# A change to a kernel

A Trainium2 kernel in Tile. Each change is traced through the code before it is run; then its result is given, and at the end why.

## The inputs

From the reference program:

~~~python
D_MODEL = 1024
BATCH = 1
SEQ = 1024
DEPTH = 1
GRID_W = 64
CTX_LEN = 256
HEAD_DIM = 64
NA_HEADS = 8
NA_WIDTH = NA_HEADS * HEAD_DIM
NA_WIN_H = 8
NA_WIN_W = 16
HY_WIDTH = D_MODEL // 2
HY_ORDER = 2
HY_SHORT = 3
HY_EMB = 33
HY_BANDS = (HY_EMB - 1) // 2
HY_FFN = 64
HY_FAST_DECAY = 0.3
HY_SLOW_DECAY = 1.5
HY_TARGET = 1e-2
HY_FILTER_SCALE = 0.008
HY_PROJ = (HY_ORDER + 1) * HY_WIDTH
FFN_HIDDEN = -(-(8 * D_MODEL) // (3 * 256)) * 256
N_MOD = 6
ROPE_THETA = 10000.0
RMS_EPS = 1e-6
NEG_INF = -1e30
IN_SPLITS = (NA_WIDTH, 2 * NA_WIDTH, 3 * NA_WIDTH, 3 * NA_WIDTH + HY_WIDTH,
             3 * NA_WIDTH + 2 * HY_WIDTH, 3 * NA_WIDTH + HY_PROJ, 3 * NA_WIDTH + HY_PROJ + D_MODEL)
IN_WIDTH = 3 * NA_WIDTH + HY_PROJ + 2 * D_MODEL
kernel_name = 'hybrid_na_hyena_dit_block'
_drawn_inputs = setup_inputs
def setup_inputs(seed: int = 0) -> dict:
    key = jax.random.key(seed)
    ks = jax.random.split(key, 32)
    f32 = jnp.float32
    def nrm(k, shape, scale):
        return jax.random.normal(k, shape, f32) * scale
    return {
        'x': nrm(ks[0], (BATCH, SEQ, D_MODEL), 1.0),
        'c': nrm(ks[1], (BATCH, D_MODEL), 1.0),
        'ctx': nrm(ks[2], (BATCH, CTX_LEN, D_MODEL), 1.0),
        'c_ctx': nrm(ks[3], (D_MODEL,), 1.0),
        'w_ada': nrm(ks[4], (DEPTH, D_MODEL, N_MOD * D_MODEL), D_MODEL ** -0.5),
        'b_ada': nrm(ks[5], (DEPTH, N_MOD * D_MODEL), 0.02),
        'norm1_g': 1.0 + nrm(ks[6], (DEPTH, D_MODEL), 0.02),
        'norm2_g': 1.0 + nrm(ks[7], (DEPTH, D_MODEL), 0.02),
        'w_in': nrm(ks[8], (DEPTH, D_MODEL, IN_WIDTH), D_MODEL ** -0.5),
        'na_rpb': nrm(ks[9], (DEPTH, NA_HEADS, 2 * NA_WIN_H - 1, 2 * NA_WIN_W - 1), 0.1),
        'hy_conv_w': nrm(ks[10], (DEPTH, HY_SHORT, HY_PROJ), HY_SHORT ** -0.5),
        'hy_conv_b': nrm(ks[11], (DEPTH, HY_PROJ), 0.02),
        'hy_ffn_w1': nrm(ks[12], (DEPTH, HY_EMB, HY_FFN), HY_EMB ** -0.5),
        'hy_ffn_b1': nrm(ks[13], (DEPTH, HY_FFN), 0.1),
        'hy_ffn_w2': nrm(ks[14], (DEPTH, HY_FFN, HY_FFN), HY_FFN ** -0.5),
        'hy_ffn_b2': nrm(ks[15], (DEPTH, HY_FFN), 0.1),
        'hy_sin_freq': 1.0 + nrm(ks[16], (DEPTH, HY_FFN), 0.05),
        'hy_ffn_w3': nrm(ks[17], (DEPTH, HY_FFN, 2 * HY_ORDER * HY_WIDTH), HY_FILTER_SCALE),
        'hy_bias': nrm(ks[18], (DEPTH, HY_ORDER, HY_WIDTH), 0.2),
        'w_na_o': nrm(ks[19], (DEPTH, NA_WIDTH, D_MODEL), NA_WIDTH ** -0.5),
        'w_hy_o': nrm(ks[20], (DEPTH, HY_WIDTH, D_MODEL), HY_WIDTH ** -0.5),
        'w_out': nrm(ks[21], (DEPTH, D_MODEL, D_MODEL), D_MODEL ** -0.5),
        'ffn_w1': nrm(ks[22], (DEPTH, D_MODEL, FFN_HIDDEN), D_MODEL ** -0.5),
        'ffn_w3': nrm(ks[23], (DEPTH, D_MODEL, FFN_HIDDEN), D_MODEL ** -0.5),
        'ffn_w2': nrm(ks[24], (DEPTH, FFN_HIDDEN, D_MODEL), FFN_HIDDEN ** -0.5),
        'final_g': 1.0 + nrm(ks[25], (D_MODEL,), 0.02),
    }
def setup_inputs(seed=0):
    import zlib
    import numpy as np
    out = dict(_drawn_inputs(seed))
    spreads = {}
    factors = {'norm1_g': 3.081, 'norm2_g': 6.051, 'na_rpb': 8.0, 'final_g': 2.835}
    for name, (base, spread) in spreads.items():
        noise = np.random.default_rng([zlib.crc32(name.encode()), seed]).standard_normal(out[name].shape)
        drawn = base * np.exp(spread * noise) if base else spread * noise
        out[name] = __import__('jax').numpy.asarray(drawn.astype(out[name].dtype))
    for name, factor in factors.items():
        out[name] = (out[name] * factor).astype(out[name].dtype)
    return out
~~~

## The kernel

This version passes the check below. Parts that the changes do not touch are left out, as marked.

~~~python
import math
from contextlib import ExitStack
import numpy as np
import concourse.bass as bass
import concourse.tile as tile
from concourse import mybir
from concourse.masks import make_identity
F32 = mybir.dt.float32
F32R = mybir.dt.float32r
AF = mybir.ActivationFunctionType
ALU = mybir.AluOpType
AX = mybir.AxisListType
PSUM = bass.MemoryType.PSUM
DRAM = bass.MemoryType.DRAM
P = 128
D = 1024
# ... lines 17 to 22 stand in the diff
S2 = math.sqrt(0.5)
RPB_FRONT = 144
RPB_LEN = 784
RPB_LOW = 95
RPB_WIN = 528
CBASE = (0, 8, 24, 32)
COFF = (15, 7, 7, -1)
TWO_PI = 2.0 * math.pi
C1 = 6.28125
C2 = TWO_PI - C1
MAGIC = 12582912.0
PI_LO = float(np.nextafter(np.float32(math.pi), np.float32(0)))
if PI_LO > math.pi:
    PI_LO = float(np.nextafter(np.float32(PI_LO), np.float32(0)))
def _constants():
    f32 = np.float32
# ... lines 39 to 41 left out
    fwd = np.zeros((4, P, 2, 3, P), f32)
    inv = np.zeros((4, P, 2, 3, P), f32)
    for ci, ks in enumerate(CLASSES):
        for j, kk in enumerate(ks):
# ... lines 46 to 49 left out
            fwd[ci, :, j, 0], fwd[ci, :, j, 1], fwd[ci, :, j, 2] = c, s, -s
            inv[ci, :, j, 0], inv[ci, :, j, 1], inv[ci, :, j, 2] = c.T, -s.T, s.T
    out["dft_f"], out["dft_i"] = fwd, inv
    L = T
# ... lines 54 to 59 left out
    out["feat"] = np.ascontiguousarray(np.concatenate([z.T, z[rev].T], 0))
    lo, hi = math.log(1e-2) / 1.5, math.log(1e-2) / 0.3
    deltas = np.abs(np.linspace(lo, hi, 512, dtype=f32))
    dec = np.exp((-t[:, None] * deltas[None, :]).astype(np.float64)).astype(f32) * f32(2.0 ** -10)
    drev = dec[rev].copy()
    drev[0] = 0.0
    both = np.stack([dec, drev], 1).reshape(4, 2, P, 2, 2, 256)
    out["decay"] = np.ascontiguousarray(both.transpose(4, 0, 3, 2, 1, 5)).reshape(2, 4, 2, P, 512)
    tok = np.arange(T)
    rows, cols = (tok // 64).astype(f32), (tok % 64).astype(f32)
    invf = (f32(10000.0) ** (-np.arange(16, dtype=f32) / f32(16))).astype(f32)
    cs, sn = np.zeros((P, T), f32), np.zeros((P, T), f32)
# ... lines 72 to 76 left out
    blk = lambda t: t.reshape(P, 2, 8, 4, 16).transpose(0, 1, 3, 2, 4).reshape(P, T)
# ... lines 78 to 83 left out
    for rb in range(2):
        for r in range(8):
            st = min(max(8 * rb + r - 4, 0), 8) - 4 * rb
            for k in range(12):
                if not st <= k < st + 8:
                    tab[r, 4 * rb:4 * rb + 4, k, :] = NEG
        for cb in range(4):
            for q in range(16):
                st = min(max(16 * cb + q - 8, 0), 48) - CBASE[cb]
                for k in range(32):
                    if not st <= k < st + 16:
# ... lines 95 to 98 left out
def _layout(i):
# ... lines 100 to 104 left out
    out["cc"] = C(np.stack([A("c")[0].reshape(8, P).T, A("c_ctx").reshape(8, P).T], -1))
# ... lines 106 to 108 left out
    out["ng"] = C(np.stack([A("norm1_g")[0].reshape(8, P).T, A("norm2_g")[0].reshape(8, P).T], 1))
# ... lines 110 to 124 left out
    for n, s in (("w_na_o", "wna"), ("w_hy_o", "why")):
        out[s] = C(A(n)[0].reshape(4, P, 8, P).transpose(2, 1, 0, 3)).reshape(8, P, 512)
    out["wout"] = C(A("w_out")[0].reshape(8, P, D))
    for n, s in (("ffn_w1", "w1"), ("ffn_w3", "w3")):
        out[s] = C(A(n)[0].reshape(8, P, NH, P).transpose(2, 1, 0, 3)).reshape(NH, P, D)
    out["w2"] = C(A("ffn_w2")[0].reshape(NH, P, D))
    out["fg"] = C(A("final_g")[None])
    return out
def _merged(*gens):
    live = [[g, n, 0] for g, n in gens]
    while live:
        live.sort(key=lambda e: (e[2] + 0.5) / e[1])
        e = live[0]
        try:
            n = next(e[0])
# ... lines 140 to 147 stand in the diff
class Block:
    def __init__(self, tc, a, out, dump=None):
        self.tc, self.nc, self.a, self.out = tc, tc.nc, a, out
        self.ready = {}
    def split(self, hi, lo, src):
        self.nc.scalar.copy(hi, src)
        self.nc.vector.tensor_sub(lo, src, hi.bitcast(F32))
    def weights(self, pool, src, n=D, tag="w"):
        nc = self.nc
        raw = pool.tile([P, D], F32, tag=tag + "r", name=tag + "r")[:, :n]
        nc.sync.dma_start(raw, src)
        hi = pool.tile([P, D], F32R, tag=tag + "h", name=tag + "h")[:, :n]
        lo = pool.tile([P, D], F32R, tag=tag + "l", name=tag + "l")[:, :n]
        self.split(hi, lo, raw)
        return hi, lo
    def gemm(self, ps, w, x, nk, width=512, pos=0):
        nc = self.nc
        (wh, wl), (xh, xl) = w, x
# ... lines 166 to 172 left out
    def setup(self, pool):
        nc, a = self.nc, self.a
        self.ident = pool.tile([P, P], F32, name="ident")
        make_identity(nc, self.ident)
# ... lines 177 to 193 left out
    def ada_early(self, pool, psf, ps):
        nc = self.nc
        b = pool.tile([P, 512], F32, tag="htmp", name="msb", bufs=3)
        nc.scalar.copy(b[:, 0:256], ps[:, 0:256])
        nc.vector.tensor_copy(b[:, 256:512], ps[:, 256:512])
        pt = psf.tile([P, 512], F32, tag="f", name="ada_t")
        for j in range(4):
            nc.tensor.transpose(pt[:, j * P:(j + 1) * P], b[:, j * P:(j + 1) * P], self.ident)
        v = pt.rearrange("p (k s j w) -> p s w j k", k=4, s=2, j=2)
        cols = lambda t: t.rearrange("p (j k) -> p j k", j=2)
        for w in range(2):
            sh, sc = cols(self.mod1[:, w, 1, :]), cols(self.mod1[:, w, 0, :])
            nc.vector.tensor_tensor(sh, v[:, 0, w], cols(self.bcol[:, 0, :]), op=ALU.add)
            nc.vector.tensor_tensor(sc, v[:, 1, w], cols(self.bcol[:, 1, :]), op=ALU.add)
            nc.vector.scalar_tensor_tensor(sc, sc, 1.0, cols(self.ng[:, 0, :]), op0=ALU.add, op1=ALU.mult)
# ... lines 209 to 215 left out
    def modulated(self, pool, psf, xs, n, mod, hi, lo):
        nc = self.nc
        for k in range(8):
            pt = psf.tile([P, 512], F32, tag="f", name="hT_ps")
            for j in range(n):
                nc.tensor.transpose(pt[:, j * P:(j + 1) * P], xs[j][:, k * P:(k + 1) * P], self.ident)
# ... lines 222 to 229 left out
    def hidden(self, pool, wpool, mp, hid, w3, hT, hcT, psf):
# ... lines 231 to 233 left out
        ps = psf.tile([P, 512], F32, tag="f", name="ada_ps")
        def load(j):
            x = pool.tile([P, D], F32, tag="x", name="x", bufs=10)
            nc.sync.dma_start(x, a["x"][j * P:(j + 1) * P, :] if j < 8 else a["ctx"][(j - 8) * P:(j - 7) * P, :])
            xs.append(x)
# ... lines 239 to 245 left out
        for k in range(8):
# ... lines 247 to 251 left out
            if k == 0:
                self.filter_hidden(mp, hid, psf)
            if 1 <= k < 5:
                load(k - 1)
            if k == 5:
                self.ready[4] = self.weights(wpool, a["w_in"][4])
        normed(0, 4, "rstd1")
        self.ada_early(pool, psf, ps)
        self.ready[5] = self.weights(wpool, a["w_in"][5])
        for j in range(4, 10):
            load(j)
        nc.gpsimd.dma_start(w3, a["fw3"])
        self.modulated(pool, psf, xs[0:4], 4, self.mod1[:, 0], hT[0][:, :, 0:512], hT[1][:, :, 0:512])
        normed(4, 6, "rstd1b")
        self.modulated(pool, psf, xs[4:8], 4, self.mod1[:, 0], hT[0][:, :, 512:T], hT[1][:, :, 512:T])
        self.modulated(pool, psf, xs[8:], 2, self.mod1[:, 1], hcT[0], hcT[1])
    def filter_hidden(self, pool, hid, psf):
# ... lines 269 to 271 left out
        z = pool.tile([66, T], F32, name="feat")
# ... lines 273 to 280 left out
        h1 = pool.tile([P, T], F32, name="fh1")
        for w, src, b, dst in ((w1, z, 0, h1), (w2, h1, 1, hid)):
            arg = pool.tile([P, T], F32, tag="farg", name="farg", bufs=1)
            kf = pool.tile([P, T], F32, tag="fkf", name="fkf", bufs=1)
            for h in range(2):
                sl = slice(h * 512, (h + 1) * 512)
                ps = psf.tile([P, 512], F32, tag="f", name="mlp_ps")
                nc.tensor.matmul(ps, w, src[:, sl], start=True, stop=True)
                nc.vector.tensor_scalar(arg[:, sl], ps, col[:, b:b + 1], col[:, 2:3], op0=ALU.add, op1=ALU.mult)
            nc.vector.tensor_scalar(kf, arg, 1.0 / TWO_PI, MAGIC, op0=ALU.mult, op1=ALU.add)
            nc.vector.tensor_scalar(kf, kf, MAGIC, None, op0=ALU.subtract)
            nc.vector.scalar_tensor_tensor(arg, kf, -C1, arg, op0=ALU.mult, op1=ALU.add)
            nc.vector.scalar_tensor_tensor(arg, kf, -C2, arg, op0=ALU.mult, op1=ALU.add)
            nc.vector.tensor_scalar(arg, arg, PI_LO, -PI_LO, op0=ALU.min, op1=ALU.max)
            nc.scalar.activation(dst, arg, AF.Sin)
    def filters(self, pool, psf, hid, w3):
        nc, a = self.nc, self.a
        for hf in range(2):
# ... lines 299 to 317 stand in the diff
                                               op0=ALU.mult, op1=ALU.add)
                x = pool.tile([P, 4, 2, 256], F32, tag="v8", name="fx")
                nc.vector.tensor_add(x[:, :, 0, :], v[1][:, :, 0, :], v[1][:, :, 1, :])
# ... lines 321 to 334 stand in the diff
        def level2(kappa, w):
            be = math.pi * (2 * kappa + 1) / 8
            t, g = math.tan(be), math.cos(be)
            x = pool.tile([P, 2, 2, 256], F32, tag="t4", name="x2")
            nc.vector.scalar_tensor_tensor(x[:, :, 0, :], w[:, 2:4, 1, :], t, w[:, 2:4, 0, :], op0=ALU.mult, op1=ALU.add)
            nc.vector.scalar_tensor_tensor(x[:, :, 1, :], w[:, 2:4, 0, :], -t, w[:, 2:4, 1, :], op0=ALU.mult, op1=ALU.add)
            fl = lambda u: u.rearrange("p a b c -> p (a b c)")
            for k, sg in ((kappa, g), (kappa + 4, -g)):
# ... lines 343 to 352 stand in the diff
            x = pool.tile([P, 2, 256], F32, tag="t2", name="x3", bufs=2)
            nc.vector.scalar_tensor_tensor(x[:, 0], b[:, 1, 1], t, b[:, 1, 0], op0=ALU.mult, op1=ALU.add)
# ... lines 355 to 366 stand in the diff
        nc.tensor.matmul(ps, m[:, 0], v.rearrange("p a b -> p (a b)"), start=True, stop=False)
# ... lines 368 to 374 stand in the diff
        nc.sync.dma_start(u, self.zd[o][hf])
        wp = pool.tile([P, 4, 2, 256], F32, tag="v8", name="wp")
        wm = pool.tile([P, 4, 2, 256], F32, tag="v8", name="wm")
        nc.vector.scalar_tensor_tensor(wp[:, :, 0, :], u[:, 4:8], S2, u[:, 0:4], op0=ALU.mult, op1=ALU.add)
        nc.scalar.mul(wp[:, :, 1, :], u[:, 4:8], -S2)
        nc.vector.scalar_tensor_tensor(wm[:, :, 0, :], u[:, 4:8], -S2, u[:, 0:4], op0=ALU.mult, op1=ALU.add)
        nc.scalar.mul(wm[:, :, 1, :], u[:, 4:8], S2)
        es = {}
        wk = {}
# ... lines 384 to 390 stand in the diff
                uv = us[j].rearrange("p (a b) -> p a b", a=2)
                t1 = pool.tile([P, 2, 256], F32, tag="t1", name="t1", bufs=1)
                t2 = pool.tile([P, 2, 256], F32, tag="t1b", name="t2", bufs=1)
                nc.vector.tensor_tensor(t1, uv, ks[:, 0:1, :].broadcast_to((P, 2, 256)), op=ALU.mult)
                nc.vector.tensor_tensor(t2, uv, ks[:, 1:2, :].broadcast_to((P, 2, 256)), op=ALU.mult)
# ... lines 396 to 402 stand in the diff
        def combine(ci, pb, bp):
            k = CLASSES[ci][0]
            e = pool.tile([P, 2, 2, 256], F32, tag="b", name="e", bufs=4)
            al = math.pi * (2 * k + 1) / 16
            t = math.tan(al)
            nc.vector.tensor_add(e[:, 0].rearrange("p a b -> p (a b)"), pb, bp)
            d = pool.tile([P, 2, 256], F32, tag="t2", name="d3", bufs=2)
            nc.vector.tensor_sub(d.rearrange("p a b -> p (a b)"), pb, bp)
            nc.vector.scalar_tensor_tensor(e[:, 1, 0], d[:, 1], -t, d[:, 0], op0=ALU.mult, op1=ALU.add)
            nc.vector.scalar_tensor_tensor(e[:, 1, 1], d[:, 0], t, d[:, 1], op0=ALU.mult, op1=ALU.add)
            es[k] = (e, math.cos(al))
            if ci % 2:
                kap = k - 4
                (ea, ca), (eb, cb) = es.pop(kap), es.pop(k)
                w = pool.tile([P, 4, 2, 256], F32, tag="v8", name="wk")
                d = pool.tile([P, 2, 2, 256], F32, tag="t4", name="d2")
                nc.vector.tensor_scalar_mul(ea[:, 1], ea[:, 1], ca)
                nc.vector.tensor_add(w[:, 0], ea[:, 0], eb[:, 0])
                nc.vector.tensor_sub(d[:, 0], ea[:, 0], eb[:, 0])
                nc.vector.scalar_tensor_tensor(w[:, 1], eb[:, 1], cb, ea[:, 1], op0=ALU.mult, op1=ALU.add)
                nc.vector.scalar_tensor_tensor(d[:, 1], eb[:, 1], -cb, ea[:, 1], op0=ALU.mult, op1=ALU.add)
                be = math.pi * (2 * kap + 1) / 8
                t = math.tan(be)
# ... lines 426 to 441 stand in the diff
        y = pool.tile([P, 8, 256], F32, tag="v8", name="yo")
        nc.vector.tensor_scalar_mul(w0[:, 2:4], w0[:, 2:4], c0)
        nc.vector.tensor_add(y[:, 0:2], w0[:, 0:2, 0, :], w2[:, 0:2, 0, :])
        nc.vector.scalar_tensor_tensor(y[:, 2:4], w2[:, 2:4, 0, :], c2, w0[:, 2:4, 0, :], op0=ALU.mult, op1=ALU.add)
        nc.vector.tensor_sub(fl(w0[:, 0:2]), fl(w0[:, 0:2]), fl(w2[:, 0:2]))
        nc.vector.scalar_tensor_tensor(fl(w0[:, 2:4]), fl(w2[:, 2:4]), -c2, fl(w0[:, 2:4]), op0=ALU.mult, op1=ALU.add)
        nc.vector.tensor_sub(y[:, 4:8], w0[:, :, 0, :], w0[:, :, 1, :])
        nc.vector.tensor_tensor(y[:, 0:4], y[:, 0:4], hx[:, 0:4], op=ALU.mult)
# ... lines 450 to 476 stand in the diff
            w = self.ready.pop(f)
            if i + 1 < len(chunks) and chunks[i + 1] not in self.ready:
                with self.tc.high_priority():
                    self.ready[chunks[i + 1]] = self.weights(wpool, self.a["w_in"][chunks[i + 1]])
            st = self.stg.tile([P, T], F32, tag="o", name="proj")
            ps = []
            for h in range(2):
                sl = slice(h * 512, (h + 1) * 512)
                ps.append(psg.tile([P, 512], F32, tag="g", name="in_ps"))
                self.gemm(ps[h], w, hT, 8, 512, h * 512)
                if f < 4:
                    nc.scalar.mul(st[:, sl].rearrange("p (c r i) -> p c r i", c=4, r=8),
                                  ps[h].rearrange("p (r c i) -> p c r i", r=8, c=4), 0.125)
                elif f < 12:
                    nc.scalar.copy(st[:, sl], ps[h])
                elif f < 24:
                    j = f - 12
                    c0, c1, c2, cb = (self.cw[:, j, n:n + 1] for n in range(4))
                    nc.scalar.activation(st[:, sl], ps[h], AF.Identity, bias=cb, scale=c1)
                    def tap(d0, d1, src, c):
                        nc.vector.scalar_tensor_tensor(st[:, d0:d1], src, c, st[:, d0:d1], op0=ALU.mult, op1=ALU.add)
                    if h == 0:
                        tap(1, 512, ps[0][:, 0:511], c0)
                        tap(0, 511, ps[0][:, 1:512], c2)
                    else:
                        tap(512, 513, ps[0][:, 511:512], c0)
                        tap(513, T, ps[1][:, 0:511], c0)
                        tap(511, T - 1, ps[1], c2)
# ... lines 505 to 514 stand in the diff
            elif f < 12:
                turn.append((st, 8, self.vd.rearrange("(n p) c -> p n c", p=P)[:, :, (f - 8) * P:(f - 7) * P]))
            elif f < 24:
                g, cc = j // 4, j % 4
                turn.append((st, 8, (self.zd[0] if g == 0 else self.hxd[g - 1])[cc // 2][:, :, (cc % 2) * P:(cc % 2 + 1) * P]))
# ... lines 520 to 526 stand in the diff
                else:
                    turn.append((sc, 2, self.vcd.rearrange("(n p) c -> p n c", p=P)[:, :, (f - 8) * P:(f - 7) * P]))
            yield
    def attention(self, pool, kpool, prep, pss, pst, psy):
        nc, a = self.nc, self.a
        rope = [kpool.tile([P, T], F32, name=f"rope{j}") for j in range(4)]
        for j in range(4):
            nc.sync.dma_start(rope[j], a["rope"][j])
        hot = kpool.tile([P, P], F32R, name="hot")
        nc.gpsimd.dma_start(hot, a["hot"])
        mask = kpool.tile([P, 2, 384], F32R, name="mask")
        nc.gpsimd.dma_start(mask, a["mask"])
        vg = self.vd.rearrange("(r c) f -> r c f", c=64)
        nbias = 3
        bias = [kpool.tile([P, 640], F32, name=f"bias{i}") for i in range(nbias)]
        for b in bias:
            nc.vector.memset(b[:, 0:256], 0.0)
        swap = [i ^ 16 for i in range(32)]
        tiles = {}
        def prepare(pr):
# ... lines 547 to 555 left out
            tl["kr"] = [prep.tile([P, T], F32R, tag=n, name=n, bufs=2) for n in ("krh", "krl")]
            x = prep.tile([P, 512], F32, tag="raw", name="kcraw", bufs=3)
            nc.sync.dma_start(x[:, 0:TC], self.kcd[pr])
            tl["kc"] = [prep.tile([P, TC], F32R, tag=n, name=n, bufs=2) for n in ("kch", "kcl")]
            self.split(*tl["kc"], x[:, 0:TC])
            for h in range(2):
                sl = slice(512 * h, 512 * h + 512)
                for nm, src in (("k", self.qkd[4 + pr]), ("q", self.qkd[pr])):
                    x = prep.tile([P, 512], F32, tag="raw", name=nm + "raw", bufs=3)
                    nc.sync.dma_start(x, src[:, sl])
                    s = prep.tile([P, 512], F32, tag="shuf", name="shuf", bufs=2)
                    nc.vector.stream_shuffle(s, x, swap)
                    if nm == "q":
                        q = [prep.tile([P, 512], F32R, tag=n, name=n, bufs=3) for n in ("qh", "ql")]
                        self.split(*q, x)
                        tl["q"].append(q)
# ... lines 572 to 575 left out
                    if nm == "q":
                        q = [prep.tile([P, 512], F32R, tag=n, name=n, bufs=3) for n in ("qrh", "qrl")]
                        self.split(*q, x)
                        tl["qr"].append(q)
# ... lines 580 to 583 left out
        def scores(it, pr, rb, cb, hh):
# ... lines 585 to 593 left out
            kc = [t[b:b + 64] for t in tl["kc"]]
            ps = pss.tile([P, T], F32, tag="s", name="s_ps")
# ... lines 596 to 599 left out
            for i, (qq, kk) in enumerate(((1, 0), (0, 1), (0, 0))):
                nc.tensor.matmul(nb, qs[qq], kw[kk], start=False, stop=(i == 2))
            for i, (qq, kk) in enumerate(((1, 0), (0, 1), (0, 0))):
                nc.tensor.matmul(cx, qc[qq], kc[kk], start=(i == 0), stop=(i == 2))
# ... lines 604 to 611 left out
        def turn(pe):
            pt = pst.tile([P, T], F32, tag="t", name="pt_ps")
            for c in range(5):
                nc.tensor.transpose(pt[:, c * P:(c + 1) * P], pe[:, c * P:(c + 1) * P], self.ident)
            pts = pool.tile([P, 640], F32, tag="pts", name="pts", bufs=4)
            nc.scalar.copy(pts, pt[:, 0:640])
            return pts
        yrow = {}
        def values(pts, pr, rb, cb):
# ... lines 621 to 628 left out
            if rb == 0 and cb == 0:
                yrow[0] = pool.tile([P, T], F32, tag="yrow", name="yrow", bufs=2)
            dst = yrow[0].rearrange("p (r c) -> p r c", c=64)[:, 8 * rb:8 * rb + 8, 16 * cb:16 * cb + 16]
            nc.scalar.copy(dst, yp[:, 0:P].rearrange("p (r c) -> p r c", c=16))
# ... lines 633 to 636 left out
        yield
        one, two = {}, {}
        for it in range(len(items) + 4):
# ... lines 640 to 644 left out
            if 0 <= j < len(items):
                two[j] = turn(one.pop(j))
            j = it - 3
            if 0 <= j < len(items) and j % 2:
                values((two.pop(j - 1), two.pop(j)), *items[j][:3])
            if it % 2:
                yield
    def hyena_out(self, pool, wo, ps1):
        nc, a = self.nc, self.a
        yh = [pool.tile([P, 4, T], F32R, name=n, bufs=1) for n in ("yhh", "yhl")]
        for c in range(4):
            for h in range(2):
                sl = slice(h * 512, (h + 1) * 512)
                raw = pool.tile([P, 512], F32, tag="g", name="yhraw")
                nc.sync.dma_start(raw, self.yhd[c][:, sl])
                self.split(yh[0][:, c, sl], yh[1][:, c, sl], raw)
        yield
        for f in range(8):
            w = self.weights(wo, a["why"][f], 512, "wf")
            for h in range(2):
                sl = slice(h * 512, (h + 1) * 512)
                ps = ps1.tile([P, 512], F32, tag="f", name="hy_ps")
                self.gemm(ps, w, yh, 4, 512, h * 512)
                g = pool.tile([P, 512], F32, tag="g", name="ghy")
                nc.sync.dma_start(g, self.gd[8 + f][:, sl])
                nc.vector.tensor_tensor(g, ps, g, op=ALU.mult)
                nc.gpsimd.dma_start(self.hyd[f][:, sl], g)
                yield
    def ada_sums(self, pool):
        nc, a = self.nc, self.a
        for part in range(2, 6):
            acc = pool.tile([P, D], F32, tag="aacc", name="aacc", bufs=1)
            nc.vector.memset(acc, 0.0)
            nc.sync.dma_start(acc[0:1, :], a["b_ada"][0:1, part * D:(part + 1) * D])
            for k in range(8):
# ... lines 680 to 686 stand in the diff
        for h in range(2):
            sl = slice(h * 512, (h + 1) * 512)
            acc = pool.tile([P, 512], F32, tag="acc", name="acc")
            nc.sync.dma_start(acc, self.accd[part][:, sl])
            ps = psf.tile([P, 512], F32, tag="f", name="al_ps")
            if gate is not None:
                nc.tensor.matmul(ps, self.ones, acc, start=True, stop=True)
                nc.scalar.copy(gate[:, sl], ps)
                continue
            for k in range(4):
                nc.tensor.matmul(ps[:, 2 * k:2 * k + 2], acc[:, k * P:(k + 1) * P], self.ones[:, 0:2],
                                 start=True, stop=True)
            src = ps[:, 0:8].rearrange("p (k t) -> p k t", t=2)[:, :, 0]
            ks = slice(4 * h, 4 * h + 4)
            if part == 3:
                nc.vector.tensor_copy(self.mod2[:, 1, ks], src)
            else:
                nc.vector.scalar_tensor_tensor(self.mod2[:, 0, ks], src, 1.0, self.ng[:, 1, ks],
                                               op0=ALU.add, op1=ALU.mult)
        yield
    def run(self):
        tc, nc, a = self.tc, self.nc, self.a
        with ExitStack() as top:
            E = top.enter_context
            cpool = E(tc.tile_pool(name="const", bufs=1))
            dr = E(tc.tile_pool(name="scratch", bufs=1, space=DRAM))
            dt = lambda n, s: dr.tile(list(s), F32, name=n)
            self.spec = [[[[dt(f"spec{o}{h}{c}{j}", (P, 512)) for j in range(2)] for c in range(4)]
                          for h in range(2)] for o in range(2)]
            self.zd = [[dt(f"z{o}{h}", (P, 8, 256)) for h in range(2)] for o in range(2)]
            self.hxd = [[dt(f"hx{o}{h}", (P, 8, 256)) for h in range(2)] for o in range(2)]
            self.yhd = [dt(f"yh{c}", (P, T)) for c in range(4)]
            self.qkd = [dt(f"qk{c}", (P, T)) for c in range(8)]
            self.kcd = [dt(f"kc{c}", (P, TC)) for c in range(4)]
            self.vd = dt("vtok", (T, 512))
            self.vcd = dt("vctok", (TC, 512))
            self.yad = [dt(f"ya{c}", (P, T)) for c in range(4)]
            self.hyd = [dt(f"hyo{c}", (P, T)) for c in range(8)]
            self.accd = {j: dt(f"acc{j}", (P, D)) for j in range(2, 6)}
            self.gd = [dt(f"gate{c}", (P, T)) for c in range(16)]
            self.setup(cpool)
            with ExitStack() as s1:
                E1 = s1.enter_context
                hpool = E1(tc.tile_pool(name="hT", bufs=1))
# ... lines 731 to 737 stand in the diff
                w3 = fpool0.tile([P, D], F32, name="fw3")
                hcT = [fpool0.tile([P, 8, TC], F32R, name=n) for n in ("hcTh", "hcTl")]
                with tc.tile_pool(name="mlp", bufs=1, side="right") as mp:
# ... lines 741 to 758 stand in the diff
                g1 = gp.tile([P, D], F32, name="g1")
                g2 = gp.tile([P, D], F32, name="g2")
                wf = E3(tc.tile_pool(name="wf", bufs=2))
                with ExitStack() as s4:
                    E4 = s4.enter_context
                    pss = E4(tc.tile_pool(name="pss", bufs=2, space=PSUM))
                    pst = E4(tc.tile_pool(name="pst", bufs=1, space=PSUM))
                    psy = E4(tc.tile_pool(name="psy", bufs=1, space=PSUM))
                    ps1 = E4(tc.tile_pool(name="ps1", bufs=1, space=PSUM))
                    kp = E4(tc.tile_pool(name="attk", bufs=1, side="right"))
                    pp = E4(tc.tile_pool(name="prep", bufs=2, side="right"))
                    ap = E4(tc.tile_pool(name="att", bufs=2))
                    hp = E4(tc.tile_pool(name="hyo", bufs=2))
                    lp = E4(tc.tile_pool(name="adal2", bufs=1))
                    def late():
                        for part, g in ((2, g1), (3, None), (4, None), (5, g2)):
                            yield from self.ada_late(lp, ps1, part, g)
                    _merge((self.attention(ap, kp, pp, pss, pst, psy), 35), (self.hyena_out(hp, wf, ps1), 17), (late(), 4))
                psf = E3(tc.tile_pool(name="psf3", bufs=8, space=PSUM))
                xpool = E3(tc.tile_pool(name="x1", bufs=1))
                x1 = [xpool.tile([P, D], F32, name=f"x1_{j}") for j in range(8)]
                with tc.tile_pool(name="w4b", bufs=3, side="right") as mp:
                    with tc.tile_pool(name="w4", bufs=2, side="right") as wp:
                        last = self.mix(wp, wf, mp, psf, g1, x1)
                    hp = E3(tc.tile_pool(name="h2", bufs=1))
                    h2 = [[hp.tile([P, 8, 512], F32R, name=f"h2{h}{n}") for n in "hl"] for h in range(2)]
                    with tc.tile_pool(name="n5", bufs=2) as np_:
                        for half in range(2):
# ... lines 787 to 789 left out
                            if half == 0:
                                self.ready["w1"] = self.weights(wf, a["w1"][0], D, "wf")
                                self.ready["w3"] = self.weights(wf, a["w3"][0], D, "wf")
                self.ffn(s3, wf, psf, g2, x1, h2)
    def mix(self, wp, wo, mp, psf, g1, x1):
        nc, a = self.nc, self.a
        ya = [wp.tile([P, 4, T], F32R, name=n, bufs=1) for n in ("yah", "yal")]
        for c in range(4):
            raw = wp.tile([P, T], F32, tag="yaraw", name="yaraw", bufs=4)
# ... lines 799 to 802 left out
        for f in range(8):
            wn = self.weights(wo, a["wna"][f], 512, "wf")
            raw = wp.tile([P, D], F32, tag="wor4", name="wor", bufs=2)
# ... lines 806 to 809 left out
            m = [mp.tile([P, T], F32R, tag=t, name=t) for t in ("mh", "ml")]
            for h in range(2):
# ... lines 812 to 814 left out
                ga = wp.tile([P, 2, 512], F32, tag="gate", name="gate")
# ... lines 816 to 820 left out
            gs.append((m, w))
# ... lines 822 to 843 left out
    def second_norm(self, np_, psf, x1, half, h2):
# ... lines 845 to 847 left out
        for jj in range(4):
            t = np_.tile([P, D], F32, tag="xn", name="xn", bufs=4)
            nc.scalar.activation(t, x1[4 * half + jj], AF.Square, accum_out=ssq[:, jj:jj + 1])
            xn.append(t)
# ... lines 852 to 855 left out
    def ffn(self, s3, wf, psf, g2, x1, h2):
        tc, nc, a = self.tc, self.nc, self.a
        wp = s3.enter_context(tc.tile_pool(name="w6", bufs=2))
        fg = wp.tile([P, D], F32, name="fg", bufs=1)
# ... lines 860 to 862 left out
        for c in range(NH):
            wa = self.ready.pop("w1", None) or self.weights(wf, a["w1"][c], D, "wf")
            wb = self.ready.pop("w3", None) or self.weights(wf, a["w3"][c], D, "wf")
            raw = wp.tile([P, D], F32, tag="w2r", name="w2r", bufs=1)
            nc.sync.dma_start(raw, a["w2"][c])
            nc.vector.tensor_tensor(raw, raw, g2, op=ALU.mult)
            w2 = [wp.tile([P, D], F32R, tag=t, name=t, bufs=G) for t in ("w2h", "w2l")]
            self.split(w2[0], w2[1], raw)
            g = [wp.tile([P, T], F32R, tag=t, name=t, bufs=G + 1) for t in ("gh", "gl")]
            for h in range(2):
# ... lines 873 to 875 left out
                pb = psf.tile([P, 512], F32, tag="f", name="b_ps")
                self.gemm(pb, wb, h2[h], 8)
                t = wp.tile([P, 512], F32, tag="silu", name="silu")
                nc.scalar.activation(t, pa, AF.Silu)
                nc.vector.tensor_tensor(t, pb, t, op=ALU.mult)
                self.split(g[0][:, sl], g[1][:, sl], t)
            gs.append((g, w2))
            if len(gs) < G:
                continue
            for j in range(8):
                self.rows(psf, x1[j], gs, j, "w2_ps")
                if c == NH - 1:
                    ssq = wp.tile([P, 1], F32, tag="ssq3", name="ssq3")
                    junk = wp.tile([P, D], F32, tag="w2r", name="junk3", bufs=1)
                    nc.scalar.activation(junk, x1[j], AF.Square, accum_out=ssq)
                    r = self.rstd(wp, ssq, 1, "rstd3")
# ... lines 892 to 896 left out
        self.pool, self.bufs = pool, bufs
    def tile(self, shape, dtype, tag, name, bufs=None):
        return self.pool.tile(shape, dtype, tag=tag, name=name, bufs=bufs or self.bufs.get(tag))
def program(nc, shapes):
    args = {n: nc.dram_tensor(f"in_{n}", s, F32, kind="ExternalInput").ap() for n, s in shapes.items()}
    out = nc.dram_tensor("out_y", (T, D), F32, kind="ExternalOutput").ap()
    with tile.TileContext(nc) as tc:
        Block(tc, args, out).run()
def kernel(**inputs):
    import concourse.bacc as bacc
    from concourse.bass_utils import run_bass_kernel_spmd
# ... lines 908 to 911 left out
    return np.asarray(r.results[0]["out_y"]).reshape(1, T, D)
~~~

## The check

Each version is built for the chip and then run in the instruction-level simulator with its race detector on. The run must end, and the outputs must be finite and agree with the reference within bounds. A version can fail by a data race, a semaphore race, a deadlock, NaN or inf, wrong values, a read of memory that it has not written, or a refusal by the build. The simulator fills memory that was never written with NaN and refuses most reads of bytes that still belong to an earlier tile. Tile gives a tile its slot at its first write; tiles of one tag take their slots in the order in which the code first writes them, while other ready work may be reordered; a deadlock over slots is found when the kernel is built.

## Change 1, to the kernel above

~~~diff
--- before.py
+++ after.py
@@ -17,6 +17,7 @@
 T = 1024
 TC = 256
 NH = 22
+SIDE = 340
 EPS = 1e-6
 NEG = -1e30
 CLASSES = ((0, 7), (4, 3), (2, 5), (6, 1))
@@ -140,8 +141,9 @@
         except StopIteration:
             live.remove(e)
             continue
-        e[2] += 1 if n is None else n
-        yield
+        n = 1 if n is None else n
+        e[2] += n
+        yield n
 def _merge(*gens):
     for _ in _merged(*gens):
         pass
@@ -299,19 +301,19 @@
             for o in range(2):
                 v = [pool.tile([P, 4, 2, 256], F32, tag="v8", name="fv") for _ in range(2)]
                 c0 = o * 512 + hf * 256
-                for n2 in range(8):
-                    if n2 % 2 == 0:
-                        for j in range(2):
-                            dec = pool.tile([P, 512], F32, tag="dec", name="dec", bufs=2)
-                            nc.sync.dma_start(dec, a["decay"][hf, n2 // 2, j])
-                            ps = psf.tile([P, 512], F32, tag="f", name="filt_ps")
-                            for n in range(2):
-                                nc.tensor.matmul(ps[:, n * 256:(n + 1) * 256],
-                                                 hid[64 * j:64 * j + 64, (n2 + n) * P:(n2 + n + 1) * P],
-                                                 w3[64 * j:64 * j + 64, c0:c0 + 256], start=True, stop=True)
-                            i = n2 % 4
-                            nc.vector.tensor_tensor(v[n2 // 4][:, i:i + 2, j, :], ps.rearrange("p (n c) -> p n c", n=2),
-                                                    dec.rearrange("p (n c) -> p n c", n=2), op=ALU.mult)
+                for n2 in range(0, 8, 2):
+                    for j in range(2):
+                        dec = pool.tile([P, 512], F32, tag="dec", name="dec", bufs=2)
+                        nc.sync.dma_start(dec, a["decay"][hf, n2 // 2, j])
+                        ps = psf.tile([P, 512], F32, tag="f", name="filt_ps")
+                        for n in range(2):
+                            nc.tensor.matmul(ps[:, n * 256:(n + 1) * 256],
+                                             hid[64 * j:64 * j + 64, (n2 + n) * P:(n2 + n + 1) * P],
+                                             w3[64 * j:64 * j + 64, c0:c0 + 256], start=True, stop=True)
+                        i = n2 % 4
+                        nc.vector.tensor_tensor(v[n2 // 4][:, i:i + 2, j, :], ps.rearrange("p (n c) -> p n c", n=2),
+                                                dec.rearrange("p (n c) -> p n c", n=2), op=ALU.mult)
+                    yield 1.3
                 b = pool.tile([1, 256], F32, tag="hb", name="hb", bufs=1)
                 nc.sync.dma_start(b, a["hbias"][0:1, o, hf, :])
                 nc.vector.scalar_tensor_tensor(v[0][0:1, 0, 0, :], b, 2.0 ** -10, v[0][0:1, 0, 0, :],
@@ -321,14 +323,18 @@
                 nc.vector.tensor_sub(x[:, :, 1, :], v[1][:, :, 1, :], v[1][:, :, 0, :])
                 fl = lambda t: t.rearrange("p a b c -> p (a b c)")
                 nc.vector.scalar_tensor_tensor(fl(v[1]), fl(x), S2, fl(v[0]), op0=ALU.mult, op1=ALU.add)
+                yield 4.6
                 nc.vector.scalar_tensor_tensor(fl(x), fl(x), -S2, fl(v[0]), op0=ALU.mult, op1=ALU.add)
-                yield
-                for ci, us in self.forward(pool, psf, v[1], x):
-                    for j in range(2):
-                        k = pool.tile([P, 512], F32, tag="ks", name="ks", bufs=3)
-                        nc.scalar.copy(k, us[j])
-                        nc.sync.dma_start(self.spec[o][hf][ci][j], k)
-                    yield
+                parts, spectra = self.forward(pool, psf, v[1], x)
+                for ci in range(5):
+                    if ci:
+                        for j, us in enumerate(spectra()):
+                            k = pool.tile([P, 512], F32, tag="ks", name="ks", bufs=3)
+                            nc.scalar.copy(k, us)
+                            nc.sync.dma_start(self.spec[o][hf][ci - 1][j], k)
+                    if ci < 4:
+                        parts()
+                        yield 5.4 if ci % 2 == 0 else 1.9
     def forward(self, pool, psf, wp, wm):
         nc = self.nc
         bs = {}
@@ -343,10 +349,13 @@
                 b = pool.tile([P, 2, 2, 256], F32, tag="b", name="b", bufs=4)
                 nc.vector.scalar_tensor_tensor(fl(b), fl(x), sg, fl(w[:, 0:2]), op0=ALU.mult, op1=ALU.add)
                 bs[k] = b
-        level2(0, wp)
-        for ci, (k, kc) in enumerate(CLASSES):
-            if ci == 2:
-                level2(2, wm)
+        classes = list(range(4))
+        queue = []
+        def parts():
+            ci = classes.pop(0)
+            if ci % 2 == 0:
+                level2(ci, wm if ci else wp)
+            k = CLASSES[ci][0]
             b = bs[k]
             al = math.pi * (2 * k + 1) / 16
             t, g = math.tan(al), math.cos(al)
@@ -355,12 +364,14 @@
             nc.vector.scalar_tensor_tensor(x[:, 1], b[:, 1, 0], -t, b[:, 1, 1], op0=ALU.mult, op1=ALU.add)
             m = pool.tile([P, 2, 3, P], F32, tag="mat", name="matf")
             nc.sync.dma_start(m, self.a["dft_f"][ci])
-            us = []
             for j in range(2):
                 av = pool.tile([P, 2, 256], F32, tag="a", name="a")
                 nc.vector.scalar_tensor_tensor(av, x, -g if j else g, b[:, 0], op0=ALU.mult, op1=ALU.add)
-                us.append(self.dft(psf, m[:, j], av))
-            yield ci, us
+                queue.append((m[:, j], av))
+        def spectra():
+            for _ in range(2):
+                yield self.dft(psf, *queue.pop(0))
+        return parts, spectra
     def dft(self, psf, m, v):
         nc = self.nc
         ps = psf.tile([P, 512], F32, tag="f", name="dft_ps")
@@ -368,7 +379,7 @@
         nc.tensor.matmul(ps[:, 0:256], m[:, 1], v[:, 1], start=False, stop=False)
         nc.tensor.matmul(ps[:, 256:512], m[:, 2], v[:, 0], start=False, stop=True)
         return ps
-    def conv(self, pool, psf, o, hf):
+    def conv(self, pool, psf, psg, o, hf):
         nc = self.nc
         fl = lambda t: t.rearrange("p a b c -> p (a b c)")
         u = pool.tile([P, 8, 256], F32, tag="v8", name="u")
@@ -384,7 +395,7 @@
         def product(ci, us):
             m = pool.tile([P, 2, 3, P], F32, tag="mat", name="mati")
             nc.sync.dma_start(m, self.a["dft_i"][ci])
-            pb = []
+            ys = []
             for j in range(2):
                 ks = pool.tile([P, 2, 256], F32, tag="k", name="k")
                 nc.sync.dma_start(ks, self.spec[o][hf][ci][j])
@@ -396,7 +407,10 @@
                 y = pool.tile([P, 2, 256], F32, tag="y", name="y")
                 nc.vector.tensor_sub(y[:, 0], t1[:, 0], t2[:, 1])
                 nc.vector.tensor_add(y[:, 1], t1[:, 1], t2[:, 0])
-                pb.append(self.dft(psf, m[:, j], y))
+                ys.append((m[:, j], y))
+            return ys
+        def inverse(ys):
+            pb = [self.dft(psf, *y) for y in ys]
             bp = pool.tile([P, 512], F32, tag="bp", name="bp")
             nc.scalar.copy(bp, pb[1])
             return pb[0], bp
@@ -426,16 +440,24 @@
                 nc.vector.scalar_tensor_tensor(w[:, 2:4, 0, :], d[:, :, 1, :], -t, d[:, :, 0, :], op0=ALU.mult, op1=ALU.add)
                 nc.vector.scalar_tensor_tensor(w[:, 2:4, 1, :], d[:, :, 0, :], t, d[:, :, 1, :], op0=ALU.mult, op1=ALU.add)
                 wk[kap] = (w, math.cos(be))
-        us, pbs = {}, {}
-        fwd = self.forward(pool, psf, wp, wm)
-        for st in range(6):
+        us, ys, pbs = {}, {}, {}
+        parts, spectra = self.forward(pool, psf, wp, wm)
+        for st in range(7):
+            n = 0
+            if 1 <= st < 5:
+                us[st - 1] = list(spectra())
+            if 2 <= st < 6:
+                pbs[st - 2] = inverse(ys.pop(st - 2))
+            if st >= 3:
+                combine(st - 3, *pbs.pop(st - 3))
+                n += 2 if st % 2 else 7
             if st < 4:
-                ci, us[st] = next(fwd)
+                parts()
+                n += 1.9 if st % 2 else 5.4
             if 1 <= st < 5:
-                pbs[st - 1] = product(st - 1, us.pop(st - 1))
-            if st >= 2:
-                combine(st - 2, *pbs.pop(st - 2))
-            yield 2.8
+                ys[st - 1] = product(st - 1, us.pop(st - 1))
+                n += 4
+            yield n
         hx = pool.tile([P, 8, 256], F32, tag="v8", name="hx")
         nc.sync.dma_start(hx, self.hxd[o][hf])
         (w0, c0), (w2, c2) = wk[0], wk[2]
@@ -450,27 +472,29 @@
         nc.vector.scalar_tensor_tensor(y[:, 4:8], y[:, 4:8], S2, hx[:, 4:8], op0=ALU.mult, op1=ALU.mult)
         if o == 0:
             nc.gpsimd.dma_start(self.zd[1][hf], y)
-        else:
-            for c in range(2):
-                st = self.stg.tile([P, T], F32, tag="o", name="yhT")
-                for h in range(2):
-                    ps = psf.tile([P, 512], F32, tag="f", name="yh_ps")
-                    for n in range(4):
-                        nc.tensor.transpose(ps[:, n * P:(n + 1) * P], y[:, 4 * h + n, c * P:(c + 1) * P], self.ident)
-                    nc.scalar.copy(st[:, h * 512:(h + 1) * 512], ps)
-                nc.gpsimd.dma_start(self.yhd[2 * hf + c], st)
-        yield 2.8
-    def tokens(self, psf, src, n, dst):
+            yield 7
+            return
+        yield 7
+        for c in range(2):
+            st = self.stg.tile([P, T], F32, tag="o", name="yhT")
+            for h in range(2):
+                ps = psg.tile([P, 512], F32, tag="c", name="yh_ps", bufs=1)
+                for n in range(4):
+                    nc.tensor.transpose(ps[:, n * P:(n + 1) * P], y[:, 4 * h + n, c * P:(c + 1) * P], self.ident)
+                nc.scalar.copy(st[:, h * 512:(h + 1) * 512], ps)
+            nc.gpsimd.dma_start(self.yhd[2 * hf + c], st)
+        yield 0.1
+    def tokens(self, psg, src, n, dst):
         nc = self.nc
         for h in range((n + 3) // 4):
             m = min(4, n - 4 * h)
-            ps = psf.tile([P, 512], F32, tag="f", name="tm_ps")
+            ps = psg.tile([P, 512], F32, tag="c", name="tm_ps", bufs=1)
             for j in range(m):
                 nc.tensor.transpose(ps[:, j * P:(j + 1) * P], src[:, (4 * h + j) * P:(4 * h + j + 1) * P], self.ident)
             st = self.stg.tile([P, 4, P], F32, tag="tm", name="tm")
             nc.scalar.copy(st[:, :m].rearrange("p a b -> p (a b)"), ps[:, :m * P])
             nc.gpsimd.dma_start(dst[:, 4 * h:4 * h + m], st[:, :m])
-    def project(self, chunks, wpool, psg, psf, hT, hcT):
+    def project(self, chunks, wpool, psg, hT, hcT):
         nc = self.nc
         turn = []
         for i, f in enumerate(chunks):
@@ -505,10 +529,10 @@
                 else:
                     nc.scalar.activation(st[:, sl], ps[h], AF.Sigmoid)
             if 4 <= f < 12:
-                pc = psf.tile([P, 512], F32, tag="f", name="ctx_ps")
+                pc = psg.tile([P, 512], F32, tag="c", name="ctx_ps", bufs=1)
                 self.gemm(pc[:, 0:TC], w, hcT, 8, TC)
             for t in turn:
-                self.tokens(psf, *t)
+                self.tokens(psg, *t)
             turn = []
             if f < 8:
                 nc.gpsimd.dma_start(self.qkd[f], st)
@@ -520,7 +544,7 @@
             else:
                 nc.gpsimd.dma_start(self.gd[f - 24], st)
             if 4 <= f < 12:
-                sc = self.stg.tile([P, TC], F32, tag="oc", name="projc", bufs=1)
+                sc = self.stc.tile([P, TC], F32, tag="oc", name="projc")
                 nc.scalar.copy(sc, pc[:, 0:TC])
                 if f < 8:
                     nc.gpsimd.dma_start(self.kcd[f - 4], sc)
@@ -680,7 +704,7 @@
                 w = pool.tile([P, D], F32, tag="wal", name="wal", bufs=1)
                 nc.sync.dma_start(w, a["w_ada"][k, :, part * D:(part + 1) * D])
                 nc.vector.scalar_tensor_tensor(acc, w, self.cs[:, k, 0:1], acc, op0=ALU.mult, op1=ALU.add)
-                yield
+                yield 1.2
             nc.gpsimd.dma_start(self.accd[part], acc)
     def ada_late(self, pool, psf, part, gate):
         nc = self.nc
@@ -731,7 +755,7 @@
                 hT = [hpool.tile([P, 8, T], F32R, name=n) for n in ("hTh", "hTl")]
                 wpool = E1(tc.tile_pool(name="w", bufs=2))
                 psg = E1(tc.tile_pool(name="psg", bufs=2, space=PSUM))
-                psf = E1(tc.tile_pool(name="psf", bufs=6, space=PSUM))
+                psf = E1(tc.tile_pool(name="psf", bufs=5, space=PSUM))
                 first = ExitStack()
                 fpool0 = first.enter_context(tc.tile_pool(name="filt0", bufs=1, side="right"))
                 hid = fpool0.tile([P, T], F32, name="hid")
@@ -741,18 +765,19 @@
                     with tc.tile_pool(name="x0", bufs=1, side="right") as xp:
                         self.hidden(xp, wpool, mp, hid, w3, hT, hcT, psf)
                 self.stg = E1(tc.tile_pool(name="stg", bufs=2))
+                self.stc = first.enter_context(tc.tile_pool(name="stc", bufs=2, side="right"))
                 def side():
                     with tc.tile_pool(name="filt", bufs=3, side="right") as fp:
                         fgen = self.filters(_Bufs(fp, t4=1, mat=2, a=2, b=4), psf, hid, w3)
-                        yield from _merged((fgen, 20), (self.ada_sums(fp), 32))
+                        yield from _merged((fgen, 97), (self.ada_sums(fp), 39))
                     first.close()
                     with tc.tile_pool(name="conv", bufs=4, side="right") as cp:
                         cp = _Bufs(cp, t4=2, bp=2)
                         for o in range(2):
                             for hf in range(2):
-                                yield from self.conv(cp, psf, o, hf)
+                                yield from self.conv(cp, psf, psg, o, hf)
                 order = list(range(4, 24)) + list(range(4)) + list(range(24, 40))
-                _merge((side(), 124), (self.project(order, wpool, psg, psf, hT, hcT), 40))
+                _merge((side(), SIDE), (self.project(order, wpool, psg, hT, hcT), 40))
             with ExitStack() as s3:
                 E3 = s3.enter_context
                 gp = E3(tc.tile_pool(name="gates", bufs=1))
~~~

### Trace

1. The hunks, in order.
   - A constant `SIDE = 340`; `_merged` now yields its weight `n`.
   - `filters`: the `n2` loop steps by 2 and yields 1.3 each trip, with a new yield between the v[1] write and the x rewrite. `forward` now returns `parts` and `spectra`, which it calls one class apart.
   - `forward`: (matrix, `av`) pairs wait in `queue`; tags "t4", "b", "t2", "mat" and "a".
   - `conv`: gets `psg`, seven steps, `product` split from `inverse`; yh transposes move to PSUM tag "c".
   - `tokens` and the context gemm `pc` use `psg` tag "c" with `bufs=1`.
   - `projc` moves from `stg` to a new pool `stc`, two buffers, right side, inside `first`.
   - `psf` drops from 6 to 5; merge weights become 97, 39 and SIDE.

2. PSUM banks. `psg` has "g" with 2 and "c" with 1, and `psf` has 5, so 8 banks of 2 KiB, all of PSUM. The `[P, 512]` F32 tiles are one bank each. The total fits exactly.

3. Does deferral in `forward` keep the classes right? `parts` pops ci = 0..3. It calls `level2(0, wp)` at ci 0 and `level2(2, wm)` at ci 2, filling bs keys 0, 4 and 2, 6. `CLASSES[ci][0]` is 0, 4, 2, 6, so every key exists when read. `spectra` pops two queue entries, in the order pushed. `forward` itself has no printed yield left, so the tuple return is an ordinary one; this closes.

4. Filter slots. "a" has 2 and "mat" has 2. At ci = 1, `spectra()` reads a0 and a1 before `parts()` writes the next two, so a wait on those slots points backwards. The loop runs ci 0..4, and at 4 it only stores class 3 into `spec[...][3]`. "v8" has 3 in `filters`: v[0], v[1], x. The next round's v[0] waits for the fx update lines, and its v[1] for `level2(0)`. All readers are earlier in program order.

5. Conv steps by hand.
   - st 0: parts 0.
   - st 1: spectra 0, parts 1, product 0.
   - st 2: spectra 1, inverse 0, parts 2, product 1.
   - st 3: spectra 2, inverse 1, combine 0, parts 3, product 2.
   - st 4: spectra 3, inverse 2, combine 1, product 3.
   - st 5: inverse 3, combine 2. st 6: combine 3.

   Each dictionary key is set before it is popped. `ys` inside `product` is local, so the outer dict is untouched.

6. Does 5 `psf` banks suffice in conv? At st 3, S2a and S2b live until product 2, I0a lives until combine 0, and I1a and I1b are being written: five. I0b was released by the copy `nc.scalar.copy(bp, pb[1])`. Even if I1b had to take I0a's bank, combine 0 needs only I0a and bp0, not I1b, so no cycle forms. st 4 gives the same count with I1a, S3a, S3b, I2a, I2b.

7. Other conv tags. "bp" has 2: bp1 is written in st 3 before combine 0 reads bp0, two live; bp2 in st 4 takes bp0's slot, read in st 3. "b" has 4, shared by b and e: e for class 0 (fifth, st 3) takes b0, last read in parts 0; class 1's takes b4, read in parts 1; class 2's (st 5) takes b2, read at st 2; class 3's (st 6) takes b6, read at st 3. "v8" has 4: u, wp, wm, wk0, then wk2 over u, hx over wp, yo over wm; each predecessor's last reader is earlier. "y": two are held until the next `inverse`, ahead of the next product's pair. No slot waits forward.

8. Tag "c" with one bank is the sharp place. In chunk f = 9, `self.gemm(pc[:, 0:TC], ...)` writes pc, then `self.tokens(psg, *t)` for st8 and sc8 wants the same bank, and the reader `nc.scalar.copy(sc, pc[:, 0:TC])` comes later in the code. Is this a cycle? The transposes wait for that copy. The copy needs pc9 and an "oc" slot. With `bufs=2`, sc8 holds one (its tokens are blocked) and sc9 takes the slot of sc7, whose release is only `nc.gpsimd.dma_start(self.kcd[f - 4], sc)`. So the copy is ready work that can go ahead of the blocked transposes. With one slot it would have closed a cycle.

9. The rest of that chain. At f = 10, sc10 needs sc8's slot, freed by tokens in chunk 9, whose "c" tiles precede pc10. At f = 11 the same applies with sc9. f = 12 has tokens only. For "o" with 2: st10 waits on tokens of st8, which waits on copy sc9, free by step 8. For f = 4..7 `turn` is empty. The yhT tiles enter "o" and "c" only in conv o = 1, whose readers follow directly, so they add no backward edge.

10. Lifetime of `stc` and hcT. Filters weigh 4 × (5.2 + 4.6 + 5.4 + 1.9 + 5.4 + 1.9) = 97.6 and ada 32 × 1.2 = 38.4, in all 136. `first.close()` comes at 136.5/340 = 0.4015, when project has run about 16 chunks. The last use of hcT is chunk index 7, and of sc11 index 8. The right-side pools close filt, stc, filt0, the reverse of opening.

11. Are DRAM tiles written before conv reads them in code order? zd[0][0] is stored in chunk index 10, zd[0][1] in 12, hxd[0][0] in 14, hxd[0][1] in 16, hxd[1] in 18 and 20. Conv (0,0) starts near chunk 16. It reads hx near weight 184, about chunk 21; conv (0,1) reads hx near 240, about chunk 28. spec's last store precedes the close. Every read follows its write.

12. SBUF in the filter phase. Left: hT 65536, w 24576, stg 8192 + 4096, total 102400. Right: hid and w3 8192, hcT 16384, stc 2048, total 26624. filt: v8 24576, dec 4096, hb 1024, t4 4096, t2 4096, mat 6144, a 4096, b 16384, ks 6144, aacc and wal 8192, total 78848. The sum is 207872. The Trainium skill's SBUF page gives 224 KiB less 16 KiB scratch, about 208 KiB, leaving about 5,000 for constants; the named ones (ident and ones 512 each, `cs` 1024, some small columns) come to under 3 KiB, though the setup lines are left out. The phase grows by only 1024; the conv phase shrinks by 1024.

13. Operands: `ps` on "c" is written by TensorE and read by ScalarE. combine reads one PSUM operand and the SBUF copy bp, which respects the PSUM page's rule of at most one PSUM tensor input for VectorE.

14. Weighing: no certain fault appears. The riskiest access is the tokens write into the sole "c" bank before pc's reader in code order; the line `self.stc = first.enter_context(tc.tile_pool(name="stc", bufs=2, side="right"))` lets that reader run. A slot deadlock there is the leading residual risk, the SBUF margin next. The forecast is a pass.

Verdict before the run: it passes the check (chance of passing: 85 in 100).

### Result

The version passed the check.

## Why change 1 passed

A near version deadlocked:

~~~text
DeadlockException: Deadlock detected!
Tile tm_ps_1360 (needed by I-1361, InstMatmult from kernel.py::493) is waiting for a slot of tag 'c' of pool 'psg' (bufs=1); all of that tag's slots are held by ctx_ps_1335.
Tile wh_1573 (needed by I-1575, InstTensorCopy from kernel.py::155) is waiting for a slot of tag 'wh' (without tag= or offset=, a tile's tag is its name) of pool 'w' (bufs=2); all of that tag's slots are held by wh_1278, wh_1409.
Tile projc_1382 (needed by I-1383, InstTensorCopy from kernel.py::548) is waiting for a slot of tag 'oc' of pool 'stg' (bufs=1); all of that tag's slots are held by projc_1237.
[cut]
~~~

From that version to this one:

~~~diff
--- before.py
+++ after.py
@@ -545,5 +545,5 @@
                 nc.gpsimd.dma_start(self.gd[f - 24], st)
             if 4 <= f < 12:
-                sc = self.stg.tile([P, TC], F32, tag="oc", name="projc", bufs=1)
+                sc = self.stc.tile([P, TC], F32, tag="oc", name="projc")
                 nc.scalar.copy(sc, pc[:, 0:TC])
                 if f < 8:
@@ -766,4 +766,5 @@
                         self.hidden(xp, wpool, mp, hid, w3, hT, hcT, psf)
                 self.stg = E1(tc.tile_pool(name="stg", bufs=2))
+                self.stc = first.enter_context(tc.tile_pool(name="stc", bufs=2, side="right"))
                 def side():
                     with tc.tile_pool(name="filt", bufs=3, side="right") as fp:
~~~

The change holds because two "oc" buffers break a slot cycle around the single PSUM bank of tag "c". In chunks f = 9 to 11, `pc` is written first, then `self.tokens(psg, *t)` asks for the same bank, and only after that in code order comes the reader `nc.scalar.copy(sc, pc[:, 0:TC])`. That copy must run ahead of the blocked transposes, which needs a free "oc" slot.

With `bufs=1`, the previous `sc`, held in `turn` for f ≥ 8, keeps the only slot until its own tokens run, and those wait for "c". The near version's message shows the cycle: `tm_ps_1360` waits for the slot held by `ctx_ps_1335`, while `projc_1382` waits for "oc" held by `projc_1237`. The `wh_1573` line is likely a consequence.

The line `self.stc = first.enter_context(tc.tile_pool(name="stc", bufs=2, side="right"))`, with `sc` drawn from it, gives the copy a second slot. The deciding rule, a slot stays held until its tile's readers have run, comes from the message and the code. The kernel before the change had one "oc" buffer too, but there `ctx_ps` and `tm_ps` came from `psf` tag "f" with six banks, so the transposes did not need the bank of `pc`.

On a chip. No chip run of this version is shown, and a pass in the simulator leaves that open.

The trace in hindsight. The forecast was right. Step 8 decided it: it named the chain, the one-slot cycle and the `bufs=2` that breaks it (step 14 quotes the line), and the near version's message confirms that cycle.



Step 12 rests on left-out setup lines for its constants, as it says; the pass settles that the build found space. Its sums recount: 102400 + 26624 + 78848 = 207872. The pass also settles the five-bank doubt of step 6 and the slot orders of steps 4 and 7 for the build.

To carry over. When tiles that shared a many-buffer tag move to a tag with one buffer, check whether a later writer of that tag precedes the earlier tile's reader in code, and whether that reader's own output slot is freed only by the blocked writer.
